# A change to a kernel

A Trainium2 kernel in raw Bass. Each change is traced through the code before it is run; then its result is given, and at the end why.

## The inputs

From the reference program:

~~~python
D_MODEL = 1024
BATCH = 1
SEQ = 512
DEPTH = 1
N_META = 16
POOL_WIDTH = D_MODEL // 2
POOL_WINDOWS = (2, 4, 8, 16)
POOL_GROUP = POOL_WIDTH // len(POOL_WINDOWS)
N_HEADS = 8
HEAD_DIM = 64
ATTN_WIDTH = N_HEADS * HEAD_DIM
Q_BLOCK = 128
RMS_EPS = 1e-6
IN_SIZES = (POOL_WIDTH, POOL_WIDTH, ATTN_WIDTH, ATTN_WIDTH, ATTN_WIDTH, ATTN_WIDTH, N_HEADS, D_MODEL, D_MODEL)
N_IN = 2 * POOL_WIDTH + 4 * ATTN_WIDTH + N_HEADS + 2 * D_MODEL
N_HEADS_2 = D_MODEL // HEAD_DIM
N_SB_HEADS = N_HEADS_2 // 2
N_CA_HEADS = N_HEADS_2 - N_SB_HEADS
D_SB = N_SB_HEADS * HEAD_DIM
D_CA = N_CA_HEADS * HEAD_DIM
D_IN = 3 * D_SB + 3 * D_CA
D_FF = 4 * D_MODEL
CHUNK = 64
LEFT_CHUNKS = 8
BAND = (LEFT_CHUNKS + 1) * CHUNK
REL_CLIP = 128
N_REL = 2 * REL_CLIP + 1
EPS = 1e-6
NEG_INF = -1e30
_drawn_inputs = setup_inputs
def setup_inputs(seed=0):
    out = dict(first_inputs(seed))
    for name, value in second_inputs(seed + 1).items():
        if name != "x":
            out[name + "_2"] = value
    return out
def setup_inputs(seed=0):
    import zlib
    import numpy as np
    out = dict(_drawn_inputs(seed))
    spreads = {}
    factors = {'meta_tokens': 3.465,
     'norm_g': 6.23,
     'final_norm_g': 2.872,
     'g_norm1_2': 8.0,
     'g_q_2': 8.0,
     'g_k_2': 8.0,
     'rel_bias_2': 8.0,
     'g_norm2_2': 8.0,
     'b_ada_2': 3.408}
    for name, (base, spread) in spreads.items():
        noise = np.random.default_rng([zlib.crc32(name.encode()), seed]).standard_normal(out[name].shape)
        drawn = base * np.exp(spread * noise) if base else spread * noise
        out[name] = __import__('jax').numpy.asarray(drawn.astype(out[name].dtype))
    for name, factor in factors.items():
        out[name] = (out[name] * factor).astype(out[name].dtype)
    return out
~~~

## The kernel

This version passes the check below. Parts that the changes do not touch are left out, as marked.

~~~python
from contextlib import ExitStack
import concourse.bass as bass
from concourse import mybir
F32 = mybir.dt.float32
F32R = mybir.dt.float32r
ALU = mybir.AluOpType
ACT = mybir.ActivationFunctionType
AX = mybir.AxisListType
D = 1024
SEQ = 512
META = 16
TOK = META + SEQ
UNIT = 2048
NEG = -1.0e30
EPS = 1e-6
NR, NH = 3, 2
# ... lines 17 to 39 stand in the diff
    out += [("rows", "w_in_2", kh, 1024) for kh in range(2)]
    for p in range(4):
        out.append(("cols", "w_in_2", 128 * p, 512 + 128 * p))
    for ch in range(2):
        for kh in (1, 0):
            out.append(("rows", "w_o_2", kh, 512 * ch))
    for q in range(4):
        for j in range(4):
            out.append(("cols", "w1_2", 1024 * q + 256 * j, 1024 * q + 256 * j + 128))
# ... lines 49 to 55 stand in the diff
def n_score(h, i):
    return 4 * h + 4 - i
def n_turn(h, j):
    return (5 * h if h in FG else 40 + 4 * (h - 8)) + 4 - j
# ... lines 60 to 74 left out
def beats_of(pieces, per_step, ready):
    flat, first = [], []
    for g, n in enumerate(per_step):
        first.append(len(flat))
        for _ in range(n):
# ... lines 80 to 93 stand in the diff
    over = [("half", 1), ("v", 5), ("za", 2), ("za", 4)] + [("ku", m + 1) for m in range(8)]
    for e_ in range(4):
        over += [("g", 4 * e_ + 2), ("g", 4 * e_ + 4), ("up", 4 * e_ + 4)]
    over += [("half", 2), ("out", 4), ("half", 3), ("out", 8), ("half", 4), ("vca", 4)]
# ... lines 98 to 103 left out
    with ExitStack() as ctx:
        def sb(name, shape, dt=F32, where=ctx):
            return where.enter_context(nc.sbuf_tensor(name, shape, dt))
        psum = ctx.enter_context(nc.psum_tensor("psum", [128, 8, 512], F32))
        bank = [psum[:, i, :] for i in range(8)]
        raw = sb("raw", [128, NR, UNIT])
        wh = sb("wh", [128, NH, UNIT], F32R)
        wl = sb("wl", [128, NH, UNIT], F32R)
# ... lines 112 to 116 left out
        ones = sb("ones", [128, TOK])
        blk = sb("blk", [128, 128])
        eps = sb("eps", [128, 1])
        mis = sb("mis", [128, 2112])
        gt = sb("gt", [128, 2, D])
# ... lines 122 to 136 stand in the diff
        wfb = sb("wfb", [128, 8, 128], where=first)
        wfh = sb("wfh", [128, 8, 128], F32R, where=first)
        wfl = sb("wfl", [128, 8, 128], F32R, where=first)
# ... lines 140 to 142 left out
        ub, us, pw = mis[:, 0:528], (mis[:, 528:1056], mis[:, 1056:1584]), mis[:, 1584:2096]
        za = gt.rearrange("p a b -> p (a b)").rearrange("p (a b) -> p a b", a=4)
# ... lines 145 to 155 left out
        y_raw = [two[:, 0, :], two[:, 1, :], y_sb[:, 0, :], y_sb[:, 1, :]]
        w1 = ExitStack()
        x1 = sb("x1", [128, 4, D], where=w1)
        gf = sb("gf", [128, D], where=w1)
# ... lines 160 to 165 stand in the diff
        sg = sgt[:, 0:2048].rearrange("p (a b) -> p a b", a=4)
        b2 = ExitStack()
        v_ca = sb("v_ca", [128, 4, 8, 128], F32R, where=b2)
# ... lines 169 to 175 left out
        bt = (sgt[:, 0:512], sgt[:, 512:1024])
        gb = (sgt[:, 1024:1537], sgt[:, 1538:2051])
        sq = two
        qs = [(q_2[:, i, :], k_2[:, i, :]) for i in range(2)] + [(mis[:, 1024:1536], mis[:, 1536:2048])]
        w2 = ExitStack()
        x2 = sb("x1b", [128, 4, D], where=w2)
        xn2 = sb("xnb", [128, 4, D], where=w2)
        w2.close()
# ... lines 184 to 200 stand in the diff
        f_qk = {p: m for m, (kind, p) in enumerate(ORDER_1) if kind == "qk"}
        beats_f, first_f = beats_of(pieces_of(FG), [0] * 16 + [1] * 112 + [1, 2] * 16,
# ... lines 203 to 214 left out
        for b_, x_ in [*enumerate(beats_f), *enumerate(beats_s)]:
# ... lines 216 to 248 left out
        def small(h, i):
            c = 320 + 4 * (n_score(h, i) % 16)
            return sm[:, c:c + 1], sm[:, c + 1:c + 2], sm[:, c + 2:c + 3]
        def n_sb(h, i):
            return n_score(h, i) - 64
# ... lines 254 to 267 stand in the diff
            return (8 * ee + 4 + i) % 3
# ... lines 269 to 273 left out
        def _(e):
            todo = [0]
            def loads_to(last):
                while todo[0] <= min(last, len(units) - 1):
# ... lines 278 to 292 stand in the diff
            e.wait_ge(v["scan"], 1)
# ... lines 294 to 301 left out
            loads_to(7)
            for m in range(10):
                for b_ in range(first_f[16 * m], first_f[16 * m + 16]):
# ... lines 305 to 317 stand in the diff
            def table(h):
                if h > 9:
                    e.wait_ge(v["score"], n_score(h - 2, 0))
                e.dma_start(bt[h % 2], rel[h - 8]).then_inc(d[f"bt{h % 2}"], 16)
# ... lines 322 to 335 stand in the diff
                e.dma_start(x2[:, i, :], kept[i]).then_inc(d[f"y{i}"], 16)
            loads_to(len(units))
# ... lines 338 to 344 stand in the diff
                        e.wait_ge(t[name], count)
                    e.wait_ge(d[f"w{n % NR}"], 16 * (n // NR + 1))
                e.activation(wh[:, w % NH, 512 * c:512 * c + 512], raw_of(n, c), ACT.Copy).then_inc(a["wh"], 1)
            def slot(w, s_):
# ... lines 349 to 363 left out
            for kt in range(8):
                e.activation(hh[:, kt, 0:META], bank[4][:, 16 * kt:16 * kt + 16], ACT.Copy,
                             scale=c_ng[:, kt:kt + 1]).then_inc(a["hm"], 1)
            e.dma_start(pw, poolw).then_inc(d["pw"], 16)
            def h_first(kt):
                e.wait_ge(t["tp0"], kt + 1)
                e.activation(hh[:, kt, META:TOK], bank[(5, 6, 4)[kt % 3]], ACT.Copy,
                             scale=c_ng[:, kt:kt + 1]).then_inc(a["hh0"], 1)
# ... lines 372 to 389 left out
            for i in range(5):
                r = 128 if i < 4 else META
                e.wait_ge(t["v"], i + 1)
                if i == 0:
                    e.wait_ge(t["tp0"], 8)
                e.activation(v2[0:r, i, :, 0:64], bank[i if i < 4 else 7][0:r, :].rearrange("p (h c) -> p h c", h=8),
                             ACT.Copy).then_inc(a["v"], 1)
                if i in (0, 2):
# ... lines 398 to 404 stand in the diff
            e.activation(fe[:, :], fe[:, :], ACT.Exp, scale=-1.0).then_inc(a["f"], 1)
# ... lines 406 to 422 left out
            def sigmoids(h, i):
                n = 128 * (i + 1)
                gg = gb[n_score(h, i) % 2]
# ... lines 426 to 429 left out
                    e.wait_ge(v["pw"], n_sb(h, i) - 2)
# ... lines 431 to 433 left out
            def turned(h, j):
                _, ph, _, _, _ = head(h)
# ... lines 436 to 481 left out
            for n in range(steps_f):
# ... lines 483 to 492 left out
                if w < W_G and k == 7:
                    kind, p = ORDER_1[n // 16]
# ... lines 495 to 504 left out
                elif w < W_G and k == 15:
                    kind, p = ORDER_1[n // 16]
# ... lines 507 to 510 left out
                    else:
                        if p:
                            e.wait_ge(v["u"], p * (p + 3) // 2)
                        e.activation(ub.rearrange("p (a b) -> p a b", a=2), psum[:, 1:3, 0:264],
                                     ACT.Copy).then_inc(a["u"], 1)
                elif k % 8 == 7:
                    i = (n - 128) // 8
                    e.wait_ge(t["g"], i + 1)
                    e.wait_ge(v["yz"], i + 1)
# ... lines 520 to 537 stand in the diff
                    if ee == 0:
# ... lines 539 to 545 stand in the diff
                            e.wait_ge(v["m"], 6 * (ee - 1) + 3 * dd + s_ // 4 + 1)
                            e.activation(sg[:, i % 4, :], bank[g_bank(ee, 2 * dd + s_ // 4)],
                                         ACT.Sigmoid).then_inc(a["g"], 1)
# ... lines 549 to 555 stand in the diff
                        if n == 0:
                            e.wait_ge(t["value"], n_turn(7, -1))
                            e.wait_ge(v["turn"], n_turn(7, -1))
                        e.activation(mh[:, n, :], two[:, 0, :], ACT.Copy).then_inc(a["mh"], 1)
# ... lines 560 to 607 left out
            def inverse(p, sub):
                e.wait_ge(t["ss"], 2 * p + sub + 1)
                e.activation(sq[:, sub, :], bank[2], ACT.Ln, scale=1.0 / 64, bias=eps[:, :]).then_inc(a["ln"], 1)
            for n in range(steps_s):
# ... lines 612 to 618 stand in the diff
                    if k == 4:
                        inverse(n // 16 - 1, 1)
                        e.wait_ge(a["ln"], 2 * (n // 16))
                        e.activation(sq[:, :, :], sq[:, :, :], ACT.Exp, scale=-0.5).then_inc(a["sq_s"], 1)
# ... lines 623 to 637 left out
                elif 96 <= n < 160 and k % 8 == 7:
# ... lines 639 to 642 left out
                    e.activation(qs[(4 + p) % 3][sub], bank[sub], ACT.Copy,
                                 scale=(0.125, 1.0)[sub]).then_inc(a["q"], 1)
# ... lines 645 to 672 left out
            for q in range(4):
# ... lines 674 to 687 left out
                for m in range(4):
                    w = W_MLP + 8 * q + 4 + m
                    for s_ in range(8):
                        slot(w, s_)
                        if q == 3 and m % 2 and s_ % 2:
                            ch, i = m // 2, s_ // 2
                            e.wait_ge(v["x3"], 2 * (24 + 4 * ch + i) + 2)
                            e.dma_start(out[128 * i:128 * i + 128, 512 * ch:512 * ch + 512],
                                        x2[:, i, 512 * ch:512 * ch + 512]).then_inc(d["out"], 16)
            e.wait_ge(d["out"], 16 * 8)
# ... lines 698 to 722 stand in the diff
                src = xm[:, :] if i == 0 else xt[:, i - 1, :]
                e.wait_ge(g["rs0"], 2 * i + 2)
                e.tensor_scalar(src, src, sm[0:src.shape[0], 310 + i:311 + i], None, ALU.mult).then_inc(v["xn0"], 1)
            e.wait_ge(a["hm"], 8)
# ... lines 727 to 750 left out
            e.tensor_tensor(wfl[:, :, :], wfb[:, :, :], wfh[:, :, :].bitcast(F32), ALU.subtract).then_inc(v["wfl"], 1)
            for i in range(5):
# ... lines 753 to 757 left out
                if i in (1, 3):
# ... lines 759 to 766 stand in the diff
            e.wait_ge(a["f"], 3)
# ... lines 768 to 771 left out
            e.tensor_tensor_scan(fc[:, :], ones[:, :], fa[:, :], 0.0, ALU.mult, ALU.add).then_inc(v["scan"], 1)
# ... lines 773 to 778 left out
                        e.tensor_tensor(za[:, n, :], bank[n % 2], za[:, n, :], ALU.mult).then_inc(v["za"], 1)
# ... lines 780 to 783 left out
            def logits(h, i):
                n = 128 * (i + 1)
                mx, _, _ = small(h, i)
# ... lines 787 to 820 left out
                e.wait_ge(g["mask1"], 2 * n_sb(h, i))
# ... lines 822 to 900 left out
                    e.tensor_tensor(y_raw[p], y_raw[p], z_raw[p], ALU.mult).then_inc(v["yz"], 1)
                else:
                    e.wait_ge(a["yh"], p + 1)
                    e.tensor_tensor(al[:, p, :], y_raw[p], ah[:, p, :].bitcast(F32), ALU.subtract).then_inc(v["yl"], 1)
            for n in range(steps_f):
# ... lines 906 to 916 left out
                for p in range(4):
                    if n == (130, 133, 136, 140)[p]:
                        pool_gate(p, 0)
                    if n == (132, 135, 138, 142)[p]:
# ... lines 921 to 940 stand in the diff
                e.wait_ge(a["g"], 4 * ee + i + 1)
                if i % 2 == 0:
                    if n:
                        e.wait_ge(a["mh"], n)
# ... lines 945 to 953 left out
                e.tensor_tensor(ml[:, n, :], two[:, 0, :], mh[:, n, :].bitcast(F32), ALU.subtract).then_inc(v["ml"], 1)
            for ee in range(4):
                for dd in range(2):
                    w = W_G + 3 * ee + dd
                    if ee == 0:
# ... lines 959 to 969 stand in the diff
                        merge_lower(2 * ee + s_ // 4)
            def residual_1(ch, i):
                o = x1[:, i, 512 * ch:512 * ch + 512]
# ... lines 973 to 975 left out
                e.tensor_tensor(o, bank[OUT_BANK[ch][i]], o, ALU.add).then_inc(v["x1"], 1)
# ... lines 977 to 988 left out
                    e.tensor_scalar(xn[:, i, :], xi, sm[:, 388 + i:389 + i], None, ALU.mult).then_inc(v["xn1"], 1)
            for w in range(W_OUT, W_VCA):
                for k in range(16):
# ... lines 992 to 995 left out
                    if w == W_VCA - 1 and k in (10, 14):
                        norm_1(k // 4 - 2, 0)
            norm_1(2, 0)
# ... lines 999 to 1030 stand in the diff
                    i = k // 4
                    e.wait_ge(a["vca"], i + 1)
                    e.tensor_tensor(v_ca[:, i, :, 64:128], bank[(4, 5, 7, 6)[i]].rearrange("p (h c) -> p h c", h=8),
                                    v_ca[:, i, :, 0:64].bitcast(F32), ALU.subtract).then_inc(v["vca"], 1)
            for n in range(steps_s):
# ... lines 1036 to 1042 stand in the diff
                    for sub in range(2):
                        e.wait_ge(v["q"], 2 * p + sub + 1)
                        e.tensor_tensor(qs[p % 3][sub], qs[p % 3][sub], sq[:, sub, :], ALU.mult).then_inc(v["qn"], 1)
                for b_ in range(first_s[n], first_s[n + 1]):
                    beat(beats_s, b_)
                if n < 64 and k % 8 == 7:
                    p, sub = n // 16, k // 8
                    e.wait_ge(a["sq"], 2 * p + sub + 1)
# ... lines 1051 to 1057 stand in the diff
                                    ALU.mult).then_inc(v["q"], 1)
                elif 80 <= n < 96 and k % 4 == 3:
                    i = k // 4
                    e.wait_ge(a["vsb"], i + 1)
# ... lines 1062 to 1065 left out
            def add_gated(j, bk, ready, n, ch, i, sem):
                o = x2[:, i, 512 * ch:512 * ch + 512]
# ... lines 1068 to 1077 stand in the diff
                    e.wait_ge(d[f"y{i}"], 32)
                e.tensor_tensor(dst, bank[bk], gt[:, j, 512 * ch:512 * ch + 512], ALU.mult).then_inc(sem, 1)
                e.wait_ge(sem, 2 * n + 1)
                e.tensor_tensor(o, o, dst, ALU.add).then_inc(sem, 1)
# ... lines 1082 to 1085 left out
            for w in range(W_O + 1, W_MLP):
                for k in range(16):
                    if k % 2:
                        slot(w, k // 2)
                    if w != W_O + 2 and k % 4 == 3:
                        ch = (w - W_O) // 2
                        add_gated(0, k // 4 + 4 * ch, t["o"], 4 * ch + k // 4, ch, k // 4, v["x2"])
                    if w == W_MLP - 1 and k in (10, 14):
                        norm_2(k // 4 - 2)
# ... lines 1095 to 1101 stand in the diff
                    e.wait_ge(v["sl"], n - 1)
                else:
# ... lines 1104 to 1110 left out
            for q in range(4):
                for j in range(4):
# ... lines 1113 to 1119 stand in the diff
                            square_lo(8 * q + 2 * j)
                    if w == W_MLP:
# ... lines 1122 to 1133 left out
        def _(e):
# ... lines 1135 to 1160 left out
            def mask_sb(h, i):
                p, gg = block_p(h, i), gb[n_score(h, i) % 2]
                n = p.shape[1]
                e.wait_ge(a["sig"], n_sb(h, i))
                e.affine_select(out=p[:, n - 128:n], in_=p[:, n - 128:n], compare_op=ALU.is_gt, fill=0.0, base=0,
                                pattern=[[-1, 128]], channel_multiplier=1).then_inc(g["mask1"], 1)
# ... lines 1167 to 1182 stand in the diff
                rstd(a["n2"], i, 388 + i, 128, g["rs2"])
            e.wait_ge(v["m"], 24)
            for i in range(2):
                e.memset(gb[i][:, 512:513], 1.0).then_inc(g["gb"], 1)
# ... lines 1187 to 1195 left out
        def _(e):
# ... lines 1197 to 1304 left out
            def turn(h, j):
# ... lines 1306 to 1309 left out
                    e.wait_ge(v["pw"], n_sb(h, i0))
                else:
                    e.wait_ge(a["norm"], n_score(h, i0))
                if prev:
                    e.wait_ge(v["turn"], prev)
                elif bk == 3:
                    e.wait_ge(v["v"], 4)
# ... lines 1317 to 1323 stand in the diff
                                      ident[:, :])
                ins.then_inc(t["turn"], 1)
            def value(h, j):
                _, ph, pl, vals, _ = head(h)
                i0, rows, w_ = max(j, 0), (128 if j >= 0 else META), 512 - 128 * max(j, 0)
# ... lines 1329 to 1339 left out
                e.matmul(bank[7][:, 128 * i0:512], lhs, ph[0:rows, PT[j]:PT[j] + w_], start=(j == 3), stop=False,
                         skip_group_check=True)
                e.matmul(bank[7][:, 128 * i0:512], lhs, pl[0:rows, PT[j]:PT[j] + w_], start=False,
                         stop=(j == LAST_J[h]), skip_group_check=True).then_inc(t["value"], 1)
            def beat(x_):
                if x_ is None:
                    return
                kind, h, i = x_
# ... lines 1348 to 1393 left out
            for i in range(4):
                w = W_G + i // 2
                for k in range(8):
# ... lines 1397 to 1411 left out
                    for b_ in range(first_f[n], first_f[n + 1]):
# ... lines 1413 to 1441 stand in the diff
                    e.wait_ge(a["g"], 4 * ee + i + 1)
                else:
                    e.wait_ge(v["m"], 3 * (2 * ee + (i - 4) // 2) + i % 2 + 1)
            for ee in range(4):
                for i in range(4) if ee else ():
                    w = W_G + 3 * ee + i // 2
# ... lines 1448 to 1455 stand in the diff
                    bank_free(8 * ee + 4 + i)
                    e.wait_ge(v["wl"], 4 * w + i + 1)
                    if ee == 0:
                        e.wait_ge(v["ol"] if i % 2 else v["yl"], 4)
                    for k in range(4):
# ... lines 1461 to 1477 stand in the diff
                            if i == 0:
                                e.wait_ge(v["wl"], 4 * w + k + 1)
                                if ch == 0:
                                    e.wait_ge(v["ml"], 4 * kh + k + 1)
# ... lines 1482 to 1514 left out
            for n in range(steps_s):
# ... lines 1516 to 1550 left out
                else:
# ... lines 1552 to 1559 left out
                    if i == 0:
                        e.wait_ge(v["wl"], 4 * w + c + 1)
                        if c == 0:
                            e.wait_ge(v["ol"], 8)
# ... lines 1564 to 1578 stand in the diff
            for b_ in range(first_s[steps_s], end_s):
# ... lines 1580 to 1632 left out
def kernel(x, meta_tokens, norm_g, w_in, b_forget, pool_w, pool_scale, w_up_pool, w_up_attn, w_out, final_norm_g,
# ... lines 1634 to 1639 left out
    def columns(v):
        return np.ascontiguousarray(np.asarray(v).reshape(-1, 128).T)
    def packed(unit):
        kind, name, p, q = unit
        if kind == "cols":
            w = a[name]
            both = np.concatenate([w[:, p:p + 128], w[:, q:q + 128]], 1)
# ... lines 1647 to 1654 stand in the diff
    f = np.tile(a["w_in"][:, C_F:C_F + 8], (1, 16)).reshape(8, 128, 128).transpose(1, 0, 2)
    far = np.clip(384 + np.arange(128)[:, None] - np.arange(512)[None, :], -128, 128) + 128
    rel = np.asarray(rel_bias_2)[0][:, far]
    arrays = {
        "x": np.asarray(x)[0],
        "meta": np.asarray(meta_tokens),
        "wall": np.stack([packed(u) for u in plan()]),
        "wf": f,
# ... lines 1663 to 1673 stand in the diff
    nc = bacc.Bacc("TRN2", target_bir_lowering=False, num_devices=1, dynamic_dma_scratch_size=1024)
    args = [nc.dram_tensor("in_" + n, v.shape, mybir.dt.from_np(v.dtype), kind="ExternalInput").ap()
# ... lines 1676 to 1680 left out
~~~

## The check

Each version is built for the chip and then run in the instruction-level simulator with its race detector on. The run must end, and the outputs must be finite and agree with the reference within bounds. A version can fail by a data race, a semaphore race, a deadlock, NaN or inf, wrong values, a read of memory that it has not written, or a refusal by the build. The simulator fills memory that was never written with NaN and refuses most reads of bytes that still belong to an earlier tile.

## Change 1, to the kernel above

~~~diff
--- before.py
+++ after.py
@@ -17,23 +17,17 @@
 C_U, C_ZP, C_Q, C_K, C_V, C_ZA, C_F, C_GP, C_GA = 0, 512, 1024, 1536, 2048, 2560, 3072, 3080, 4104
 ORDER_1 = (("qk", 0), ("qk", 1), ("uz", 0), ("qk", 2), ("uz", 1), ("qk", 3), ("uz", 2), ("uz", 3))
 def plan():
-    ada = [("ada", "w_ada_2", kt, g) for g in range(3) for kt in range(8)]
     out = [("rows", "w_in", kh, C_V) for kh in range(2)]
     out += [("cols", "w_in", C_ZA + 256 * j, C_ZA + 256 * j + 128) for j in range(2)]
     for kind, p in ORDER_1:
         a, b = (C_Q, C_K) if kind == "qk" else (C_ZP, C_U)
         out.append(("cols", "w_in", a + 128 * p, b + 128 * p))
     for e in range(4):
-        n = ((0, 1, 1), (2, 2, 2), (0, 2, 2), (2, 2, 0))[e]
-        for i, d in enumerate((2 * e, 2 * e + 1)):
-            out.append(("cols", "w_in", C_GP + 128 * d, C_GA + 128 * d))
-            out += [ada.pop(0) for _ in range(n[i])]
+        out += [("cols", "w_in", C_GP + 128 * d, C_GA + 128 * d) for d in (2 * e, 2 * e + 1)]
         out.append(("up", "", e, 0))
-        out += [ada.pop(0) for _ in range(n[2])]
     for ch in range(2):
         for kh in range(2):
             out.append(("rows", "w_out", kh, 512 * ch))
-            out += [ada.pop(0) for _ in range(2)]
     out += [("rows", "w_in_2", kh, 2560) for kh in range(2)]
     for p in range(4):
         out.append(("cols", "w_in_2", 1536 + 128 * p, 2048 + 128 * p))
@@ -49,7 +43,6 @@
         for ch in range(2):
             for kh in range(2):
                 out.append(("rows", "w2_2", 2 * q + kh, 512 * ch))
-    assert not ada
     return out
 FG, CA, SB = range(8), range(8, 16), range(16, 24)
 LAST_J = {h: -1 if h in FG else 0 for h in range(24)}
@@ -80,14 +73,12 @@
             flat.append(pieces.pop(0) if pieces and ready(pieces[0]) <= g else None)
     first.append(len(flat))
     return flat + pieces + [None] * 6, first
-def program(nc, x, meta, wall, wf, poolw, params, fng, bada, rel, out):
+def program(nc, x, meta, wall, wf, poolw, params, fng, wada, crow_in, rel, out):
     units = plan()
     crows = nc.dram_tensor("c_rows", (8, TOK), F32, kind="Internal").ap()
     kept = nc.dram_tensor("x_kept", (4, 128, D), F32, kind="Internal").ap()
-    at_unit = [n for n, u in enumerate(units) if u[0] != "ada"]
-    ada_before = [[n for n in range(at_unit[w - 1] + 1 if w else 0, at_unit[w])] for w in range(len(at_unit))]
-    ada_index = {n: a for a, n in enumerate(n for n, u in enumerate(units) if u[0] == "ada")}
-    NW = len(at_unit)
+    gates = nc.dram_tensor("gate_rows", (2, D), F32, kind="Internal").ap()
+    NW = len(units)
     W_V, W_ZA, W_1, W_G = 0, 2, 4, 12
     W_OUT = 24
     W_VCA, W_CA, W_VSB, W_SB, W_O, W_MLP = 28, 30, 34, 36, 40, 44
@@ -122,15 +113,15 @@
         sgt = sb("sgt", [128, 2056])
         two = sb("two", [128, 2, SEQ])
         tmp = sb("tmp", [128, 2, SEQ])
-        cols = sb("cols", [128, 4, 8])
-        prm = sb("prm", [128, 39])
-        cact = sb("cact", [128, 8])
+        cols = sb("cols", [128, 2, 8])
+        prm = sb("prm", [128, 79])
+        mod = sb("mod", [128, 48])
         half = sb("half", [128, 16])
         sm = sb("sm", [128, 512])
         ccol = sb("ccol", [128, 4, 8])
-        acc = mis[:, 0:2048]
-        c_ng, c_ps, c_g1, c_g2, c_c, c_gqk, c_bf = (prm[:, 0:8], prm[:, 8:12], prm[:, 12:20], prm[:, 20:28],
-                                                    prm[:, 28:36], prm[:, 36:38], prm[:, 38:39])
+        crow, products = mis[:, 0:1024], mis[:, 1024:2048]
+        c_ng, c_ps, c_g1, c_g2, c_gqk, c_bf, c_bada = (prm[:, 0:8], prm[:, 8:12], prm[:, 12:20], prm[:, 20:28],
+                                                       prm[:, 28:30], prm[:, 30:31], prm[:, 31:79])
         first = ExitStack()
         xt = sb("xt", [128, 4, D], where=first)
         xm = sb("xm", [META, D], where=first)
@@ -160,6 +151,7 @@
         w1a = ExitStack()
         mh = sb("mh", [128, 8, SEQ], F32R, where=w1a)
         ml = sb("ml", [128, 8, SEQ], F32R, where=w1a)
+        wa = sb("wa", [128, 2, D], where=w1a)
         w1a.close()
         xn = sb("xn", [128, 4, D], where=w1)
         w1.close()
@@ -184,17 +176,17 @@
         s2 = (sgt[:, 0:512], sgt[:, 512:1024])
         def sems(of, *names):
             return {n: ctx.enter_context(nc.semaphore(of + n)) for n in names}
-        d = sems("dma_", "w0", "w1", "w2", "xm", "small", "wf", "pw", "x0", "x1", "x2", "x3", "c", "cb0", "cb1", "bada",
-                 "y0", "y1", "y2", "y3", "gf", "k0", "k1", "k2", "k3", "bt0", "bt1", "out")
-        t = sems("pe_", "half", "tpm", "tp0", "v", "f", "tpc", "za", "qz", "ku", "y", "g", "up", "ada", "out", "tp1",
+        d = sems("dma_", "w0", "w1", "w2", "xm", "small", "wf", "pw", "x0", "x1", "x2", "x3", "c", "cb0", "cb1", "wa0", "wa1", "crow",
+                 "y0", "y1", "y2", "y3", "gf", "g0", "g1", "gt0", "gt1", "k0", "k1", "k2", "k3", "bt0", "bt1", "out")
+        t = sems("pe_", "half", "tpm", "tp0", "v", "f", "tpc", "za", "qz", "ku", "y", "g", "up", "out", "tp1",
                  "vca", "pq", "ss", "vsb", "o", "tp2", "w1", "w2", "score", "turn", "value")
-        a = sems("act_", "wh", "sq0", "hm", "hh0", "wfh", "v", "f", "cact", "za", "q", "k", "z", "u", "zs", "yh", "g", "mh",
-                 "ada", "n1", "n2", "hh1", "vca", "sq", "ln", "sq_s", "vsb", "n3", "hh2", "r", "sh",
+        a = sems("act_", "wh", "sq0", "hm", "hh0", "wfh", "v", "f", "crow", "za", "q", "k", "z", "u", "zs", "yh", "g", "mh",
+                 "n1", "n2", "hh1", "vca", "sq", "ln", "sq_s", "vsb", "n3", "hh2", "r", "sh",
                  "exp", "norm", "sig", "sig1", "turn", "o", "oh")
-        v = sems("dve_", "wl", "xn0", "hm", "hl0", "wfl", "v", "f", "scan", "cact", "cc", "za", "u", "y", "yz", "yl", "m",
-                 "ml", "acc", "ada", "x1", "xk", "xn1", "t1", "hl1", "vca", "q", "qn", "vsb", "x2", "xn2", "t2", "hl2",
+        v = sems("dve_", "wl", "xn0", "hm", "hl0", "wfl", "v", "f", "scan", "crow", "cc", "za", "u", "y", "yz", "yl", "m",
+                 "ml", "tile", "mod", "ada", "x1", "xk", "xn1", "t1", "hl1", "vca", "q", "qn", "vsb", "x2", "xn2", "t2", "hl2",
                  "r2", "sl", "x3", "score", "max", "rcp", "scan_s", "pw", "turn", "o", "oz", "ol")
-        g = sems("pool_", "const", "rs0", "acc", "rs1", "rs2", "rs3", "mask", "mask1", "bt", "gb")
+        g = sems("pool_", "const", "rs0", "rs1", "rs2", "rs3", "mask", "mask1", "bt", "gb")
         def raw_of(n, c):
             return raw[:, n % NR, 512 * c:512 * c + 512]
         steps_f = 16 * 10
@@ -254,14 +246,12 @@
         def ends(x):
             return x is not None and x[0] == "V" and x[2] == LAST_J[x[1]]
         UPPER, LOWER = {0: 0, 1: 1, 3: 2, 5: 3}, {2: 0, 4: 1, 6: 2, 7: 3}
-        def ada_slot(w, slot):
-            if w + 1 >= NW:
-                return []
-            todo = [(n, c) for n in ada_before[w + 1] for c in range(4)]
-            return [x_ for k, x_ in enumerate(todo) if k * 8 // len(todo) == slot]
-        ADA_OVER = {W_G + 6: 0, W_G + 11: 1, W_CA: 2}
-        ADA_BANK = {(0, 0): 3, (1, 0): 6, (2, 0): 3, (2, 1): 6, (3, 0): 7, (4, 0): 2, (5, 0): 3, (5, 1): 6}
-        N_ADA = {(0, 0): 1, (1, 0): 2, (2, 0): 3, (2, 1): 4, (3, 0): 5, (4, 0): 6, (5, 0): 7, (5, 1): 8}
+        tiles_of = {}
+        for w_ in range(W_G + 2, W_OUT + 3):
+            for s_ in (3, 7) if w_ < W_OUT and (w_ - W_G) % 3 == 2 else (1, 3, 5, 6) if w_ >= W_OUT else (1, 2, 4, 6, 7):
+                if len(tiles_of) < 48:
+                    tiles_of[w_, s_] = len(tiles_of)
+        assert len(tiles_of) == 48
         def g_bank(ee, i):
             return (8 * ee + i) % 3
         def up_bank(ee, i):
@@ -278,15 +268,8 @@
                     n = todo[0]
                     todo[0] += 1
                     if n >= NR:
-                        if n - NR in ada_index:
-                            e.wait_ge(v["acc"], 4 * ada_index[n - NR] + 4)
-                        else:
-                            e.wait_ge(v["wl"], 4 * at_unit.index(n - NR) + 4)
+                        e.wait_ge(v["wl"], 4 * (n - NR) + 4)
                     e.dma_start(raw[:, n % NR, :], wall[n]).then_inc(d[f"w{n % NR}"], 16)
-                    if n in ada_index and units[n][2] == 0:
-                        gg = units[n][3]
-                        e.wait_ge(g["acc"], gg + 1)
-                        e.dma_start(acc[0:1, :], bada[gg:gg + 1, :]).then_inc(d["bada"], 16)
             for i in range(4):
                 e.dma_start(xt[:, i, :], x[128 * i:128 * i + 128, :]).then_inc(d[f"x{i}"], 16)
             loads_to(5)
@@ -305,13 +288,13 @@
                     x_ = beats_f[b_]
                     if x_ and x_[0] == "S" and x_[2] == 0 and x_[1] + 2 in FG:
                         row_of_c(x_[1] + 2)
-                loads_to(at_unit[W_1 + m + 1] + NR)
+                loads_to(W_1 + m + 1 + NR)
             e.wait_ge(v["ol"], 4)
             e.wait_ge(t["value"], n_turn(7, -1))
             for i in range(4):
                 e.dma_start(x1[:, i, :], x[128 * i:128 * i + 128, :]).then_inc(d[f"y{i}"], 16)
             e.dma_start(gf[:, :], fng.to_broadcast([128, D])).then_inc(d["gf"], 16)
-            loads_to(at_unit[W_VCA] + NR)
+            loads_to(W_VCA + NR)
             for i in range(4):
                 e.wait_ge(v["xk"], i + 1)
                 e.dma_start(kept[i], x1[:, i, :]).then_inc(d[f"k{i}"], 16)
@@ -322,14 +305,14 @@
             e.wait_ge(v["m"], 24)
             table(8)
             table(9)
-            loads_to(at_unit[W_CA] + NR)
+            loads_to(W_CA + NR)
             for m in range(10):
                 for b_ in range(first_s[16 * m], first_s[16 * m + 16]):
                     x_ = beats_s[b_]
                     if x_ and x_[0] == "S" and x_[2] == 0 and x_[1] + 2 in CA:
                         table(x_[1] + 2)
-                loads_to(at_unit[W_CA + m + 1] + NR)
-            loads_to(at_unit[W_O + 1] + NR)
+                loads_to(W_CA + m + 1 + NR)
+            loads_to(W_O + 1 + NR)
             e.wait_ge(t["value"], n_turn(23, 0))
             for i in range(4):
                 e.wait_ge(d[f"k{i}"], 16)
@@ -338,7 +321,7 @@
         @block.scalar
         def _(e):
             def upper(w, c):
-                n = at_unit[w]
+                n = w
                 if c == 0:
                     if w >= NH:
                         name, count = over[w - NH]
@@ -398,7 +381,6 @@
                     upper(2, i // 2)
             upper(2, 2)
             upper(2, 3)
-            e.activation(sm[:, 300:308], c_c, ACT.Sigmoid).then_inc(a["cact"], 1)
             e.wait_ge(v["f"], 2)
             e.activation(fe[:, :], fa[:, :], ACT.Abs).then_inc(a["f"], 1)
             e.wait_ge(a["f"], 1)
@@ -520,18 +502,8 @@
                     e.activation(sg[:, i, :], bank[i % 3], ACT.Sigmoid).then_inc(a["g"], 1)
             for b_ in range(first_f[steps_f], end_f):
                 beat(beats_f, b_)
-            def ada_rows(w, s_):
-                if s_ != 4 or w not in ADA_OVER:
-                    return
-                for which in (2 * ADA_OVER[w], 2 * ADA_OVER[w] + 1):
-                    if which not in (2, 5):
-                        continue
-                    for c in range(2):
-                        e.wait_ge(t["ada"], N_ADA[which, c])
-                        if which == 2 and c == 0:
-                            e.wait_ge(v["ol"], 4)
-                        e.activation(gt[:, which // 3, 512 * c:512 * c + 512], bank[ADA_BANK[which, c]],
-                                     ACT.Copy).then_inc(a["ada"], 1)
+            e.wait_ge(d["crow"], 16)
+            e.activation(products, crow, ACT.Sigmoid).then_inc(a["crow"], 1)
             for ee in range(4):
                 for dd in range(2):
                     w = W_G + 3 * ee + dd
@@ -539,7 +511,6 @@
                         continue
                     for s_ in range(8):
                         slot(w, s_)
-                        ada_rows(w, s_)
                         if s_ % 4 == 3:
                             i = 4 * ee + 2 * dd + s_ // 4
                             e.wait_ge(t["g"], i + 1)
@@ -549,7 +520,6 @@
                 w = W_G + 3 * ee + 2
                 for s_ in range(8):
                     slot(w, s_)
-                    ada_rows(w, s_)
                     if s_ % 4 == 3:
                         n = 2 * ee + s_ // 4
                         e.wait_ge(v["m"], 3 * n + 3)
@@ -612,7 +582,6 @@
                 w, k = W_CA + n // 16, n % 16
                 if k % 2:
                     slot(w, k // 2)
-                    ada_rows(w, k // 2)
                 if 16 <= n < 80:
                     if k == 2:
                         inverse(n // 16 - 1, 0)
@@ -698,25 +667,27 @@
         @block.vector
         def _(e):
             def lower(w, c):
-                n = at_unit[w]
+                n = w
                 e.wait_ge(a["wh"], 4 * w + c + 1)
                 cs = slice(512 * c, 512 * c + 512)
                 e.tensor_tensor(wl[:, w % NH, cs], raw_of(n, c), wh[:, w % NH, cs].bitcast(F32),
                                 ALU.subtract).then_inc(v["wl"], 1)
-            def add_up(n, c):
-                kt, third = units[n][2], units[n][3]
-                if c == 0:
-                    e.wait_ge(d[f"w{n % NR}"], 16 * (n // NR + 1))
-                    if kt == 0:
-                        e.wait_ge(d["bada"], 16 * (third + 1))
-                if kt:
-                    e.wait_ge(v["acc"], 4 * (ada_index[n] - 1) + c + 1)
-                cs = slice(512 * c, 512 * c + 512)
-                e.scalar_tensor_tensor(acc[:, cs], raw_of(n, c), cact[:, kt:kt + 1], acc[:, cs], ALU.mult,
-                                       ALU.add).then_inc(v["acc"], 1)
+            def sum_up(m):
+                e.wait_ge(d[f"wa{m % 2}"], 16 * (m // 2 + 1))
+                e.wait_ge(v["tile"], m) if m else e.wait_ge(v["crow"], 1)
+                e.tensor_tensor_reduce(out=products, in0=wa[:, m % 2, :], in1=crow, scale=1.0, scalar=0.0,
+                                       op0=ALU.mult, op1=ALU.add, accum_out=sm[:, m:m + 1]).then_inc(v["tile"], 1)
+                if m % 24 == 23:
+                    s_ = m // 24
+                    e.wait_ge(v["tile"], m + 1)
+                    e.tensor_tensor(mod[:, 24 * s_:24 * s_ + 24], sm[:, 24 * s_:24 * s_ + 24],
+                                    c_bada[:, 24 * s_:24 * s_ + 24], ALU.add).then_inc(v["mod"], 1)
+                    e.wait_ge(v["mod"], s_ + 1)
+                    e.scalar_tensor_tensor(cols[:, s_, :], mod[:, 24 * s_ + 8:24 * s_ + 16], 1.0, (c_g1, c_g2)[s_],
+                                           ALU.add, ALU.mult).then_inc(v["ada"], 1)
             def slot(w, s_):
-                for n, c in ada_slot(w, s_):
-                    add_up(n, c)
+                if (w, s_) in tiles_of:
+                    sum_up(tiles_of[w, s_])
                 if s_ in LOWER and w + 1 < NW:
                     lower(w + 1, LOWER[s_])
             for i in range(5):
@@ -759,8 +730,6 @@
                     lower(2, i // 2)
             lower(2, 2)
             lower(2, 3)
-            e.wait_ge(a["cact"], 1)
-            e.tensor_tensor(cact[:, :], c_c, sm[:, 300:308], ALU.mult).then_inc(v["cact"], 1)
             e.wait_ge(t["f"], 2)
             e.tensor_scalar(fa[:, 0:META], bank[6][:, 0:META], c_bf, None, ALU.add).then_inc(v["f"], 1)
             e.tensor_scalar(fa[:, META:TOK], bank[5], c_bf, None, ALU.add).then_inc(v["f"], 1)
@@ -921,20 +890,8 @@
                         pool_gate(p, 1)
             for b_ in range(first_f[steps_f], end_f):
                 beat(beats_f, b_)
-            def ada_cols(w, s_):
-                if s_ != 4 or w not in ADA_OVER:
-                    return
-                for which in (2 * ADA_OVER[w], 2 * ADA_OVER[w] + 1):
-                    if which in (2, 5):
-                        continue
-                    j = {0: 0, 1: 1, 3: 2, 4: 3}[which]
-                    src = bank[ADA_BANK[which, 0]][:, 0:16].rearrange("p (a b) -> p a b", b=2)[:, :, 0]
-                    e.wait_ge(t["ada"], N_ADA[which, 0])
-                    if which in (0, 3):
-                        e.tensor_copy(cols[:, j, :], src).then_inc(v["ada"], 1)
-                    else:
-                        e.scalar_tensor_tensor(cols[:, j, :], src, 1.0, c_g1 if which == 1 else c_g2, ALU.add,
-                                               ALU.mult).then_inc(v["ada"], 1)
+            e.wait_ge(a["crow"], 1)
+            e.tensor_tensor(crow, crow, products, ALU.mult).then_inc(v["crow"], 1)
             def merge(ee, i):
                 n = 2 * ee + i // 2
                 e.wait_ge(t["up"], 4 * ee + i + 1)
@@ -959,11 +916,9 @@
                         continue
                     for s_ in range(8):
                         slot(w, s_)
-                        ada_cols(w, s_)
                 w = W_G + 3 * ee + 2
                 for s_ in range(8):
                     slot(w, s_)
-                    ada_cols(w, s_)
                     if s_ % 2:
                         merge(ee, s_ // 2)
                     if s_ % 4 == 3:
@@ -999,32 +954,32 @@
             norm_1(3, 0)
             for i in range(4):
                 norm_1(i, 1)
-            def h_mod(kt, j, tp, up, done, mod):
+            def h_mod(kt, j, tp, up, done):
                 if kt < 8:
                     e.wait_ge(tp, kt + 1)
                     if kt == 0:
-                        e.wait_ge(v["ada"], mod)
+                        e.wait_ge(v["ada"], j + 1)
                     if kt > 1:
                         e.wait_ge(up, kt - 1)
                     elif kt == 0 and j == 0:
                         e.wait_ge(a["mh"], 8)
                     elif kt == 0:
                         e.wait_ge(v["qn"], 8)
-                    e.tensor_scalar(two[:, kt % 2, :], bank[kt % 4], cols[:, j + 1, kt:kt + 1], cols[:, j, kt:kt + 1],
-                                    ALU.mult, ALU.add).then_inc(v["t1"] if j == 0 else v["t2"], 1)
+                    e.tensor_scalar(two[:, kt % 2, :], bank[kt % 4], cols[:, j, kt:kt + 1],
+                                    mod[:, 24 * j + kt:24 * j + kt + 1], ALU.mult, ALU.add).then_inc(v["t1"] if j == 0 else v["t2"], 1)
                     e.wait_ge(up, kt + 1)
                     e.tensor_tensor(hl[:, kt, 0:SEQ], two[:, kt % 2, :], hh[:, kt, 0:SEQ].bitcast(F32),
                                     ALU.subtract).then_inc(done, 1)
             for kt in range(4):
-                h_mod(kt, 0, t["tp1"], a["hh1"], v["hl1"], 2)
+                h_mod(kt, 0, t["tp1"], a["hh1"], v["hl1"])
             for k in range(16):
                 if k in (4, 8, 12):
-                    h_mod(3 + k // 4, 0, t["tp1"], a["hh1"], v["hl1"], 2)
+                    h_mod(3 + k // 4, 0, t["tp1"], a["hh1"], v["hl1"])
                 if k % 2:
                     slot(W_VCA, k // 2)
             for k in range(16):
                 if k == 0:
-                    h_mod(7, 0, t["tp1"], a["hh1"], v["hl1"], 2)
+                    h_mod(7, 0, t["tp1"], a["hh1"], v["hl1"])
                 if k % 2:
                     slot(W_VCA + 1, k // 2)
                 if k % 4 == 3:
@@ -1036,7 +991,6 @@
                 w, k = W_CA + n // 16, n % 16
                 if k % 2:
                     slot(w, k // 2)
-                    ada_cols(w, k // 2)
                 if 16 <= n < 80 and k == 6:
                     p = n // 16 - 1
                     e.wait_ge(a["sq_s"], p + 1)
@@ -1051,7 +1005,7 @@
                     if sub == 0 and p == 0:
                         e.wait_ge(v["xn1"], 4)
                     if sub == 0 and p == 2:
-                        e.wait_ge(t["ada"], 8)
+                        e.wait_ge(v["tile"], 48)
                     if sub == 0 and p == 3:
                         e.wait_ge(t["score"], n_score(9, 0))
                     e.tensor_scalar(qs[p % 3][sub], bank[sub], c_gqk[:, sub:sub + 1], (0.125, 1.0)[sub], ALU.mult,
@@ -1068,10 +1022,10 @@
                 dst = tmp[:, n % 2, :]
                 e.wait_ge(ready, n + 1)
                 if n == 0 and j == 0:
-                    e.wait_ge(a["ada"], 2)
+                    e.wait_ge(d["gt0"], 16)
                     e.wait_ge(v["ol"], 12)
                 elif n == 0:
-                    e.wait_ge(a["ada"], 4)
+                    e.wait_ge(d["gt1"], 16)
                 if n >= 2:
                     e.wait_ge(sem, 2 * n - 2)
                 if j == 0 and ch == 0:
@@ -1095,7 +1049,7 @@
             norm_2(2)
             norm_2(3)
             for kt in range(4):
-                h_mod(kt, 2, t["tp2"], a["hh2"], v["hl2"], 4)
+                h_mod(kt, 1, t["tp2"], a["hh2"], v["hl2"])
             def square(n):
                 e.wait_ge(a["r"], n + 1)
                 if n >= 2:
@@ -1113,7 +1067,7 @@
                     w = W_MLP + 8 * q + j
                     for s_ in range(8):
                         if w == W_MLP and 1 <= s_ <= 4:
-                            h_mod(3 + s_, 2, t["tp2"], a["hh2"], v["hl2"], 4)
+                            h_mod(3 + s_, 1, t["tp2"], a["hh2"], v["hl2"])
                         slot(w, s_)
                         if s_ == 3 and w != W_MLP:
                             square(8 * q + 2 * j)
@@ -1167,16 +1121,27 @@
                 e.wait_ge(a["sig1"], n_sb(h, i))
                 e.affine_select(out=gg[:, 384:512], in_=gg[:, 384:512], compare_op=ALU.is_gt, fill=1.0, base=0,
                                 pattern=[[-1, 128]], channel_multiplier=1).then_inc(g["mask1"], 1)
+            def gate_rows(s_):
+                e.wait_ge(v["mod"], s_ + 1)
+                e.dma_start(gates[s_].rearrange("(c p) -> p c", p=128),
+                            mod[:, 24 * s_ + 16:24 * s_ + 24]).then_inc(d[f"g{s_}"], 16)
+                e.wait_ge(d[f"g{s_}"], 16)
+                e.dma_start(gt[:, s_, :], gates[s_:s_ + 1, :].to_broadcast([128, D])).then_inc(d[f"gt{s_}"], 16)
             for x_ in beats_f:
                 if x_ and x_[0] == "S":
                     mask_fg(*x_[1:])
             e.wait_ge(t["y"], 4)
             e.wait_ge(v["u"], 14)
-            e.memset(acc, 0.0).then_inc(g["acc"], 1)
-            e.wait_ge(t["ada"], 2)
-            e.memset(acc, 0.0).then_inc(g["acc"], 1)
-            e.wait_ge(t["ada"], 5)
-            e.memset(acc, 0.0).then_inc(g["acc"], 1)
+            e.dma_start(crow, crow_in.to_broadcast([128, D])).then_inc(d["crow"], 16)
+            e.wait_ge(t["value"], n_turn(7, -1))
+            e.wait_ge(v["ol"], 4)
+            for m in range(48):
+                if m > 1:
+                    e.wait_ge(v["tile"], m - 1)
+                e.dma_start(wa[:, m % 2, :], wada[m]).then_inc(d[f"wa{m % 2}"], 16)
+                if m == 26:
+                    gate_rows(0)
+            gate_rows(1)
             for i in range(4):
                 rstd(a["n1"], i, 384 + i, 128, g["rs1"])
             for i in range(4):
@@ -1317,7 +1282,7 @@
                 if bk == 3 and n == after_vsb:
                     e.wait_ge(v["vsb"], 4)
                 if h == 8 and j == 3:
-                    e.wait_ge(a["ada"], 4)
+                    e.wait_ge(v["vca"], 4)
                 for i in range(i0, 4):
                     o = off(h, i) + (m + 128 * j if j >= 0 else 0)
                     ins = e.transpose(bank[bk][:, 128 * (i - i0):128 * (i - i0) + 128], head(h)[0][:, o:o + 128],
@@ -1413,29 +1378,6 @@
                         beat(beats_f[b_])
             for b_ in range(first_f[steps_f], end_f):
                 beat(beats_f[b_])
-            def ada(w, s_):
-                if s_ != 4 or w not in ADA_OVER:
-                    return
-                for which in (2 * ADA_OVER[w], 2 * ADA_OVER[w] + 1):
-                    o = 1024 * (which % 2)
-                    e.wait_ge(v["acc"], 32 * (which // 2 + 1))
-                    if which == 0:
-                        e.wait_ge(v["turn"], n_turn(7, -1))
-                    if which == 2:
-                        e.wait_ge(v["ada"], 2)
-                    if which == 5:
-                        e.wait_ge(v["vca"], 4)
-                    if which in (2, 5):
-                        for c in range(2):
-                            e.matmul(bank[ADA_BANK[which, c]], ones[:, 0:128],
-                                     acc[:, o + 512 * c:o + 512 * c + 512], start=True,
-                                     stop=True).then_inc(t["ada"], 1)
-                        continue
-                    for c in range(8):
-                        ins = e.matmul(bank[ADA_BANK[which, 0]][:, 2 * c:2 * c + 2],
-                                       acc[:, o + 128 * c:o + 128 * c + 128], ones[:, 0:2], start=(c == 0),
-                                       stop=(c == 7), skip_group_check=True)
-                    ins.then_inc(t["ada"], 1)
             def bank_free(n):
                 ee, i = (n - 3) // 8, (n - 3) % 8
                 if i < 4:
@@ -1448,8 +1390,6 @@
                     bank_free(8 * ee + i)
                     for k in range(8):
                         ins = by_cols(w, i % 2, k, bank[g_bank(ee, i)], META, SEQ, k == 0, k == 7, i % 2 == 0)
-                        if k % 2 and k < 7:
-                            ada(w, 4 * (i % 2) + k // 2)
                     ins.then_inc(t["g"], 1)
                 w = W_G + 3 * ee + 2
                 for i in range(4):
@@ -1461,17 +1401,15 @@
                         o, kt = 512 * i + 128 * k, 4 * (i % 2) + k
                         ins = three(bank[up_bank(ee, i)], wh[:, w % NH, o:o + 128], wl[:, w % NH, o:o + 128],
                                     ah[:, kt, :], al[:, kt, :], k == 0, k == 3)
-                        if k == 1:
-                            ada(w, 2 * i)
                     ins.then_inc(t["up"], 1)
             for ch in range(2):
                 for kh in range(2):
                     w = W_OUT + 2 * ch + kh
                     for i in range(4):
                         if kh == 0 and ch == 0 and i == 0:
-                            e.wait_ge(v["ada"], 3)
+                            e.wait_ge(v["m"], 22)
                         if kh == 0 and ch == 0 and i == 3:
-                            e.wait_ge(a["ada"], 2)
+                            e.wait_ge(v["turn"], n_turn(7, -1))
                         if kh == 0 and ch == 1 and i == 0:
                             e.wait_ge(v["m"], 24)
                         for k in range(4):
@@ -1564,15 +1502,13 @@
                     ins = by_rows(w, c, 4 + c, bank[i], (ah, al), 128 * i, 128, c == 0, False)
                     if k == 15:
                         ins.then_inc(t["half"], 1)
-                if k % 2:
-                    ada(w, k // 2)
                 if 16 <= n < 80 and k in (1, 3):
                     p, sub = n // 16 - 1, k // 2
                     e.wait_ge(a["sq"], 2 * p + sub + 1)
                     if p or sub:
                         e.wait_ge(a["ln"], 2 * p + sub)
                     else:
-                        e.wait_ge(v["ada"], 4)
+                        e.wait_ge(v["hl1"], 7)
                     e.matmul(bank[2], blk[:, :], sq[:, sub, :], start=True, stop=True).then_inc(t["ss"], 1)
                 for b_ in range(first_s[n], first_s[n + 1]):
                     beat(beats_s[b_])
@@ -1647,8 +1583,6 @@
             return both.reshape(8, 128, 256).transpose(1, 0, 2).reshape(128, UNIT)
         if kind == "rows":
             return a[name][512 * p:512 * p + 512, q:q + 512].reshape(4, 128, 512).transpose(1, 0, 2).reshape(128, UNIT)
-        if kind == "ada":
-            return a[name][128 * p:128 * p + 128, UNIT * q:UNIT * q + UNIT]
         tiles = [a[s][:, 128 * d:128 * d + 128].reshape(4, 128, 128).transpose(1, 0, 2).reshape(128, 512)
                  for d in (2 * p, 2 * p + 1) for s in ("up", "ua")]
         return np.concatenate(tiles, 1)
@@ -1663,11 +1597,12 @@
         "poolw": np.asarray(pool_w)[0].transpose(1, 0, 2).reshape(128, 512),
         "params": np.concatenate([
             columns(np.asarray(norm_g)[0]), columns(np.asarray(pool_scale)[0]), columns(np.asarray(g_norm1_2)[0]),
-            columns(np.asarray(g_norm2_2)[0]), columns(np.asarray(c_2)[0]),
+            columns(np.asarray(g_norm2_2)[0]),
             np.stack([np.tile(np.asarray(g_q_2)[0], 2), np.tile(np.asarray(g_k_2)[0], 2)], 1),
-            np.tile(np.asarray(b_forget)[0], 16).reshape(128, 1)], 1),
+            np.tile(np.asarray(b_forget)[0], 16).reshape(128, 1), columns(np.asarray(b_ada_2)[0])], 1),
         "fng": np.asarray(final_norm_g).reshape(1, D),
-        "bada": np.asarray(b_ada_2)[0].reshape(3, UNIT),
+        "wada": a["w_ada_2"].T.reshape(48, 128, D),
+        "crow": np.asarray(c_2).reshape(1, D),
         "rel": rel,
     }
     arrays = {n: np.ascontiguousarray(v) for n, v in arrays.items()}
~~~

### Trace

1. Hunks in order.
- `plan()` drops the 24 "ada" units, so `units` equals the working order and `at_unit[w]` becomes `w`.
- `program` takes `wada, crow_in` for `bada` and adds the DRAM tensor `gates`.
- `cols` goes to [128,2,8], `prm` to 79 columns, and `cact` becomes `mod` [128,48]. `acc` becomes `crow` and `products` in `mis`. `wa` [128,2,1024] is added to `w1a`.
- Semaphores: `wa0`, `wa1`, `crow`, `g0`, `g1`, `gt0`, `gt1`, `tile` and `mod` are new. `acc`, `cact`, `bada` and the PE and ACT `ada` go.
- `tiles_of` replaces the `ADA_*` tables, and the sync queue's load thresholds lose `at_unit`.
- ACT loses `ada_rows` and takes one Sigmoid on `crow`. DVE takes `sum_up`, and `h_mod` reads `cols` and `mod`.
- Pool loses three memsets and takes the loads of `crow` and `wa` plus `gate_rows`.
- PE loses `ada`, and four bank waits change. Host arrays follow.

2. `tiles_of` count. Range(14, 27): w=14 gives 2; 15 and 16 give 5 each; 17 gives 2; 18 and 19 give 10; 20 gives 2; 21 and 22 give 10; 23 gives 2, total 38. Units 24 and 25 give 4 each, total 46, and (26,1) and (26,3) are tiles 46 and 47. The assert of 48 holds, in the order DVE walks the slots.

3. Raw ring. Unit n waits `v["wl"] >= 4*(n-3)+4`. `loads_to(17)` waits for 60, which is unit 14, lowered during w=13 inside the first steps. `loads_to(31)` waits for 116, unit 28, lowered in w=27. By then `x1` and `gf` have been issued earlier on the same queue, so DVE is not held by them.

4. Arithmetic. `wada[m]` holds outputs 128m..128m+127 as rows, so `sm[p,m]` is output 128m+p. `columns(b_ada_2)` gives the same layout, 48 columns. Within a half, 0..7 is shift, 8..15 scale, 16..23 gate, matching old `which` 0, 1, 2. `prm` sums as 8+4+8+8+2+1+48 = 79 and the slices agree. The array order `fng, wada, crow, rel` matches the signature. `crow * sigmoid(crow)` replaces the old `cact`.

5. Does `crow` overwrite live pool data? Pool waits `t["y"] 4` and `v["u"] 14` before the DMA, the waits that guarded the old memset over the same 2048 columns. ACT writes `products` only after `d["crow"] 16`, and DVE multiplies after `a["crow"] 1`. Tile 0 waits `v["crow"] 1`. Closed.

6. `wa` ring. m=0 and 1 load without a tile wait. m=2 waits tile 1, so tile 0 has been read. m=47 waits tile 46, so tile 45 has been read. DVE waits 16*(m//2+1), and the next DMA on that semaphore is issued only after this one was consumed, so no two of its increments mix. Consecutive writes of `products` wait `v["tile"] >= m`. The accumulator columns are read after `v["tile"] 24` or 48, and `cols` after `v["mod"]`. The same-engine read-after-write hazard is therefore guarded.

7. Can Pool and DVE block each other? Pool starts `wa` after `t["value"]` final and `v["ol"] 4`. DVE first needs tile 0 at W_G+2, s_=3. PE waits `v["ol"] 4` at up i=1, and `merge(0,1)` follows that slot, so ol 4 must already have come earlier on DVE. At m=26 Pool has seen tile 25, which lies after the first `mod` in DVE order, so `gate_rows(0)` passes. `gate_rows(1)` needs only tile 48, before `rs1` is needed at w=27. No cycle.

8. `wa` memory. It sits above `x1`, `gf`, `mh` and `ml`, so `xn` (16 KiB at the start of `mh`) misses it. Old tenants of the first phase are released by the two waits that also guard `x1`. For `v_ca`, ACT's write follows the PE matmul on unit 28. That matmul needs unit 28's `wl`, issued in w=27, after tile 47 in w=26. `qs[2]` in `mis` waits `v["tile"] 48`. Closed on the printed lines; the first-phase layout is left out.

9. Gates. `gates` is written, `d["g0"] 16` is waited for, then it is read back as a broadcast. The Trainium skill (DMA page) names exactly that semaphore wait as the needed order. `gt` shares bytes with `za`, whose readers end before `v["ol"] 4`, already waited for. `add_gated` waits `gt0` or `gt1`. Other aliases of `gt[:,1]` in left-out lines cannot be seen.

10. Is the gate store legal? Its last destination dimension has step 128, so it is 1024 four-byte descriptors, 64 per engine plus the completing one, issued from Pool with `dynamic_dma_scratch_size=1024`. The debugging page lists too many descriptors for the Pool carveout as a hang cause, but gives it for 16 KiB. How the ring is sized at 1024 is not stated. This remains an open risk, as does any builder rule on strided last dimensions.

11. PE bank waits.
- The first out group's wait `v["ada"] 3` becomes `v["m"] 22`, later in DVE order than the old slot-4 read (about m 21).
- Group i=3's `a["ada"] 2` guarded banks 3 and 6. With the ada matmuls gone, their last users are the turns, covered by `v["turn"]` final.
- `turn(8,3)` waits `v["vca"] 4`. That follows `h_mod(7)` reading bank 3 and the vca read of bank 6.
- The `ss` matmul in bank 2 waits `v["hl1"] 7`, after `h_mod(6)` read bank 2. The four hold together.

12. Space. Small tiles grow by 256 bytes. `w1` rises from 52 to 60 KiB, but its peak competes with the first and `b2` stacks, whose sizes are left out. The total cannot be formed. Semaphores come to 33+25+36+45+10 = 149, under the 256 on the core, of which some are reserved.

13. `tensor_tensor_reduce` reads two SBUF tensors on the same start partition and writes SBUF, so the cross-quadrant hang does not apply. Columns 0..47 of `sm` lie clear of the printed uses (310 upward).

14. Weighing. No printed line yields a race, cycle or wrong value. The riskiest new access is the Pool DMA into `wa`, closed by `e.wait_ge(v["tile"], m - 1)` and the start waits. What remains is a build refusal from the strided gate store or from space, possible but not shown. The version is expected to pass.

Verdict before the run: it passes the check (chance of passing: 66 in 100).

### Result

The version was refused by the build.

~~~text
ValueError: Your last dimension for gate_rows ap.ap=[[1, 128], [128, 8]] isn't contiguous! This results in O(n) DMAs for 1 element each. Fix or silence with `dma_start(..., allow_slow_non_contiguous=True)` or `with nc.allow_non_contiguous_dma(reason=...)`, which add [1, 1] padding
  line 1613, in kernel: program(nc, *args, out)
  line 1087, in program: @block.gpsimd
  line 1143, in _: gate_rows(0)
  line 1126, in gate_rows: e.dma_start(gates[s_].rearrange("(c p) -> p c", p=128),
~~~

## Trying a fix

Step 10 left this open as a builder rule on strided last dimensions. In `[[1, 128], [128, 8]]` the pair `[128, 8]` is `c` of `"(c p) -> p c"` in `gate_rows(0)`. Without an opt-in the store needs unit step in `c`; permuting the gate outputs on the host supplies it.

~~~diff
--- before.py
+++ after.py
@@ -1124,5 +1124,5 @@
             def gate_rows(s_):
                 e.wait_ge(v["mod"], s_ + 1)
-                e.dma_start(gates[s_].rearrange("(c p) -> p c", p=128),
+                e.dma_start(gates[s_].rearrange("(p c) -> p c", c=8),
                             mod[:, 24 * s_ + 16:24 * s_ + 24]).then_inc(d[f"g{s_}"], 16)
                 e.wait_ge(d[f"g{s_}"], 16)
@@ -1590,4 +1590,8 @@
     far = np.clip(384 + np.arange(128)[:, None] - np.arange(512)[None, :], -128, 128) + 128
     rel = np.asarray(rel_bias_2)[0][:, far]
+    ada_order = np.arange(6 * D).reshape(6, D)
+    for third in (2, 5):
+        ada_order[third] = ada_order[third].reshape(128, 8).T.reshape(-1)
+    ada_order = ada_order.reshape(-1)
     arrays = {
         "x": np.asarray(x)[0],
@@ -1600,7 +1604,7 @@
             columns(np.asarray(g_norm2_2)[0]),
             np.stack([np.tile(np.asarray(g_q_2)[0], 2), np.tile(np.asarray(g_k_2)[0], 2)], 1),
-            np.tile(np.asarray(b_forget)[0], 16).reshape(128, 1), columns(np.asarray(b_ada_2)[0])], 1),
+            np.tile(np.asarray(b_forget)[0], 16).reshape(128, 1), columns(np.asarray(b_ada_2)[0][ada_order])], 1),
         "fng": np.asarray(final_norm_g).reshape(1, D),
-        "wada": a["w_ada_2"].T.reshape(48, 128, D),
+        "wada": a["w_ada_2"].T[ada_order].reshape(48, 128, D),
         "crow": np.asarray(c_2).reshape(1, D),
         "rel": rel,
~~~

The store becomes `[[8, 128], [1, 8]]`. Gate column `c`, partition `p` now holds output `8*p + c`, in weights and bias alike, so `gates[s_]` is in natural order and the broadcast stays as it was. Shift and scale keep their layout. No space, semaphore or wait changes. The tensor block had not been built at the refusal, and the first-phase layout under `wa` is left out, so a hidden race remains the main risk. Chance of passing: 77 in 100.

The patched version failed with a data race.

~~~text
RaceCondition: Single-core race (core 0)
READ(y_sb) without proper synchronization with prior op WRITE(wa) that updates dma_wa1 to 16, but this READ only waited on dma_wa1 >= 0. The prior op is SDMA packets on SWDGE queue 0 (qPoolDynamic) engines 0,1,2,3,4,5,6,7,8,9,10,11,12,13,14,15 (#2 on engine 0).
Prior Instruction I-4609 :  PL DMACopy out=[dt.float32@wa_set+1024:[[2048, 128], [1, 1024]]] in=[dt.float32@in_wada_set+131072:[[1024, 128], [1, 1024]]] queue=qPoolDynamic mode=Copy oob_is_err=True cce_op=AluOpType.bypass single_packet=False ant_dge_precooked=False  update:S[dma_wa1]+=16
Current Instruction I-2617 : DVE TensorTensor wait:S[act_zs]>=3 out=[dt.float32@y_sb_set:[[1024, 128], [1, 512]]] in=[dt.float32@y_sb_set:[[1024, 128], [1, 512]], dt.float32@sgt_set+1024:[[2056, 128], [1, 512]]] op=AluOpType.mult  update:S[dve_yz]++1
~~~

### A second try, on top of the first

The first fault is gone: the build accepts the gate store, and the run shows a race it hid. `I-4609` is Pool's load for m=1: source offset 131072 is 128*1024, target `wa[:, 1, :]`, semaphore `dma_wa1`. `I-2617` multiplies `y_raw[2]`, which is `y_sb[:, 0, :]`, in place after `act_zs` 3, so the two buffers share bytes. Pool waits for the last `t["value"]` and `v["ol"]` 4, which end the attention chain. Neither counts `pool_gate`, whose p=2 multiply is issued from n=136 on; the heads can finish earlier. Change 1 placed `wa` there under the waits of `x1`. A repair must wait for the last readers of `y_raw`: the subtraction counted in `v["yl"]`, which itself follows `a["yh"]`. `v["yl"]` 4 covers both engines and both halves of `wa`.

~~~diff
--- before.py
+++ after.py
@@ -1136,4 +1136,5 @@
             e.wait_ge(t["value"], n_turn(7, -1))
             e.wait_ge(v["ol"], 4)
+            e.wait_ge(v["yl"], 4)
             for m in range(48):
                 if m > 1:
~~~

With `v["yl"]` 4 every in-place multiply, ACT rounding and subtraction on `y_raw` precedes the first load of `wa`. DVE reaches that count in its step loop, before `sum_up` needs any tile, and Pool's masks are already issued, so no cycle arises. No bytes or semaphores are added. Left are other tenants around `wa` in left-out lines, in the first phase and in `b2`, and faults later in the run that this race hid. Chance of passing: 72 in 100.

The patched version passed the check.

The first try ran the gate layout without the wait: it got past the build and stopped at the race, so the values it gives were first checked together with the wait. The patched version was not run on a chip. The gate store is now contiguous, so the refusal is answered without an opt-in. The wait orders the pool branch before `wa`, giving up any overlap of the first loads with its last gating. The run showed shared bytes for `wa[:, 1, :]` alone; "covers both halves of `wa`" rests on left-out layout.

## Why change 1 failed

The deciding rule comes from the builder's message: in a raw Bass kernel like this one, a `dma_start` whose last dimension is not contiguous is refused unless the call or its context allows it. The Trainium skill's DMA page gives the cost behind it, one descriptor per element. Before the change the gate rows came from PE banks through ACT copies, and no such store existed.

The second fault has its own rule: a DMA that reuses bytes must be ordered after the last reads and writes of the old tensor, on whichever branch they stand. In this kernel the waits for the attention branch do not order all of the pool branch. The earlier kernel put only the loads of `x1` and `gf` directly behind those two waits, and it passed the same check. Its `mh` and `ml` are written after merges that wait for `t["up"]`, and PE's first `up` product waits for `v["yl"]` 4.

On a chip. The build refuses this version, so no program exists and nothing reaches a chip.

The trace in hindsight. Step 10 found the right line and the right shape, and named a builder rule on strided last dimensions as possible. It then left this as an open risk, and step 14 forecast a pass. It weighed mainly descriptor room; whether the builder demands an explicit opt-in was not settled.

Step 12 miscounts: the Pool group holds 9 semaphores, not 10, so the total is 33+25+36+45+9 = 148, still under the 256 on the core, of which some are reserved.

Step 8 wrote "Closed on the printed lines" although the first-phase layout could not be seen. The second run showed that `wa` lies over part of `y_sb`, and that the two waits that guard `x1` do not release it. The "closed" of step 14, which rests on step 8, was wrong for the same reason, as was its statement that no printed line yields a race. Listing each wait beside the branch it ends would have shown that `t["value"]` and `v["ol"]` do not cover `v["yl"]` 4. Step 9's ordering of store and broadcast through `d["g0"]` holds.

To carry over. When a change adds to a raw Bass kernel like this one a `dma_start` with a rearranged DRAM side, write out its [step, count] pairs; if the last dimension is not contiguous, expect the build to refuse it unless it is explicitly allowed, and look first for a host layout that makes it contiguous. When a new buffer is stacked above an old one, do not take the old one's waits as enough: find the last reads and writes of the bytes under the new part, and check that the waits cover them.
